# A change to a kernel

A Trainium2 kernel in raw Bass. Each change is traced through the code before it is run; then its result is given, and at the end why.

## The inputs

From the reference program:

~~~python
D_MODEL = 1024
BATCH = 1
SEQ = 256
DEPTH = 2
N_EVEN = (DEPTH + 1) // 2
N_ODD = DEPTH // 2
DN_ALPHA = (2.0 * DEPTH) ** 0.25
DN_BETA = (8.0 * DEPTH) ** -0.25
LN_EPS = 1e-5
NEG = -1e30
Q_BLOCK = 128
GM_WIDTH = D_MODEL // 2
GM_GROUPS = 4
GM_GROUP_DIM = GM_WIDTH // GM_GROUPS
GM_CHUNK = 128
MLA_HEADS = 8
MLA_NOPE = 64
MLA_ROPE = 32
MLA_V = 64
MLA_Q_RANK = D_MODEL // 4
MLA_KV_RANK = D_MODEL // 8
ROPE_BASE = 10000.0
AB_IN = 2 * GM_WIDTH + MLA_Q_RANK + MLA_KV_RANK + MLA_ROPE
AB_MIX = GM_WIDTH + MLA_HEADS * MLA_V
AB_SPLITS = (GM_WIDTH, 2 * GM_WIDTH, 2 * GM_WIDTH + MLA_Q_RANK,
             2 * GM_WIDTH + MLA_Q_RANK + MLA_KV_RANK)
NSA_HEADS = 16
NSA_GROUPS = 2
NSA_HPG = NSA_HEADS // NSA_GROUPS
NSA_DH = 64
NSA_CMP_LEN = 32
NSA_CMP_STRIDE = 16
NSA_CMP_HIDDEN = 256
NSA_SEL_LEN = 64
NSA_TOPK = 8
NSA_SEL_QBLOCK = 64
NSA_WINDOW = 512
NSA_BRANCHES = 3
NSA_KV = NSA_GROUPS * NSA_DH
C_MIX = NSA_HEADS * NSA_DH
NSA_FORCE = 1e4
MOE_GROUPS = 4
TOP_K = 2
def setup_inputs(seed=0):
    out = dict(first_inputs(seed))
    for name, value in second_inputs(seed + 1).items():
        if name != "x":
            out[name + "_2"] = value
    return out
def setup_inputs(seed=0):
    import zlib
    import numpy as np
    out = dict(_drawn_inputs(seed))
    spreads = {}
    factors = {'ab_gm_ln_b': 3.218,
     'ab_mla_q_norm': 4.335,
     'c_gate_b': 2.726,
     'mlstm_b_i_2': 45.608,
     'mlstm_norm_w_2': 3.019,
     'norm_xattn_w_2': 8.0,
     'norm_mem_w_2': 3.113,
     'norm_final_w_2': 8.411}
    for name, (base, spread) in spreads.items():
        noise = np.random.default_rng([zlib.crc32(name.encode()), seed]).standard_normal(out[name].shape)
        drawn = base * np.exp(spread * noise) if base else spread * noise
        out[name] = __import__('jax').numpy.asarray(drawn.astype(out[name].dtype))
    for name, factor in factors.items():
        out[name] = (out[name] * factor).astype(out[name].dtype)
    return out
~~~

## The kernel

This version passes the check below. Parts that the changes do not touch are left out, as marked.

~~~python
import math
from contextlib import ExitStack
import numpy as np
import concourse.bass as bass
from concourse import mybir
F32 = mybir.dt.float32
F32R = mybir.dt.float32r
I32 = mybir.dt.int32
U32 = mybir.dt.uint32
ALU = mybir.AluOpType
ACT = mybir.ActivationFunctionType
AX_X = mybir.AxisListType.X
P = 128
TOK = 256
TT = TOK // P
D = 1024
KD = D // P
# ... lines 18 to 22 left out
DN_ALPHA = (2.0 * DEPTH) ** 0.25
# ... lines 24 to 27 left out
        self.sem, self.count, self.base = sem, 0, 0
    def up(self, n=1):
        self.count += n
        return self.sem, n
# ... lines 32 to 34 left out
    def now(self):
        return self.sem, self.count
# ... lines 37 to 54 left out
    def next(self, src, split=False):
# ... lines 56 to 63 left out
    def take(self, pe, src):
        tile = self.next(src)
        pe.wait_ge(*tile.landed)
        return tile.whole
# ... lines 68 to 87 left out
def idle_products(c, pe, n, bank):
    for _ in range(n):
        c.nc.tensor.matmul(c.psum[:, bank, 0:TOK], c.ident[:, :], c.mask[:, :], start=True, stop=True)
# ... lines 91 to 97 left out
class Core:
# ... lines 99 to 115 left out
    def new_sem(self, name):
        return self.ctx.enter_context(self.nc.semaphore(name))
    def sig(self, name):
        if name not in self.signals:
            self.signals[name] = Signal(self.new_sem(name))
        return self.signals[name]
# ... lines 122 to 132 left out
    def join(self, pool=True):
# ... lines 134 to 137 left out
        def _(pe):
            pe.drain().then_inc(*s.up())
            pe.wait_ge(s.sem, total)
        @self.block.scalar
        def _(act):
            act.drain().then_inc(*s.up())
            act.wait_ge(s.sem, total)
        @self.block.vector
        def _(dve):
            dve.drain().then_inc(*s.up())
            dve.wait_ge(s.sem, total)
        if pool:
            @self.block.gpsimd
            def _(pool):
                pool.drain().then_inc(*s.up())
                pool.wait_ge(s.sem, total)
# ... lines 154 to 160 left out
    c.S, c.S_rounded = c.sb_twice("scores", [P, 2, 8, TOK])
    c.PT, c.PT_rounded = c.sb_twice("probs_turned", [P, 2, 512])
    c.diag = c.PT[:, :, :].rearrange("p j (t n) -> p j t n", n=P)[:, :, 0:TT]
    c.scaled = c.S[:, :, :, :].rearrange("p a b t -> p (a b t)")[:, 0:TT * D].rearrange("p (t d) -> p t d", d=D)
    c.neg_max, c.row_sum = c.sb("neg_max", [P, 2, 8]), c.sb("row_sum", [P, 2, 8])
    c.recip = c.sb("recip", [P, 8])
    c.stats, c.rstd = c.sb("norm_stats", [P, 4, 8, 2]), c.sb("norm_rstd", [P, 4, 8, 1])
    c.var, c.newton = c.sb("norm_var", [P, 4, 8, 1]), c.sb("norm_newton", [P, 8, 1])
    c.bn = c.sb("norm_parts", [P, 8, 2, 6])
    c.gain, c.bias = c.sb("gain", [P, D]), c.sb("bias", [P, D])
# ... lines 171 to 176 left out
    c.xs = (c.xh[:, :, :], xl[:, :, :])
# ... lines 178 to 194 left out
    def _(dve):
        nc.vector.memset(c.recip[:, 0:1], 0.0).then_inc(*primed.up())
    @c.block.scalar
    def _(act):
        act.dma_start(c.x[:, :, :], c.arg["x"][0].rearrange("(t p) d -> p t d", p=P)).then_inc(*x_landed.up(16))
        act.wait_ge(*primed.now())
        nc.scalar.activation(c.recip[:, 0:1], c.recip[:, 0:1], ACT.Copy)
        act.wait_ge(*x_landed.now())
# ... lines 203 to 206 left out
    def _(pool):
        for dst, src in items:
            pool.dma_start(dst, src, allow_slow_non_contiguous=True).then_inc(*landed.up(16))
# ... lines 210 to 212 left out
    def _(act):
        for dst, src in items:
            act.dma_start(dst, src, allow_slow_non_contiguous=True).then_inc(*landed.up(16))
        act.wait_ge(*landed.now())
def bcast(v, n=P):
    return v.partition_broadcast(n)
def transpose_stage(c, groups, join=True, before=None, first_bank=0, needs=None, name="blocks"):
    nc = c.nc
    turned, copied = c.sig(f"{name}_turned"), {"act": c.sig(f"{name}_copied_act"), "dve": c.sig(f"{name}_copied_dve"),
                                              "both": c.sig("turned_split")}
# ... lines 223 to 249 left out
    def _(act):
        copies(act, "act", lambda d, s: nc.scalar.activation(d, s, ACT.Copy))
    @c.block.vector
    def _(dve):
        copies(dve, "dve", nc.vector.tensor_copy)
# ... lines 255 to 265 left out
def rows_to_columns(c, src, dst, n, join=True):
# ... lines 267 to 276 left out
def norm_stage(c, items, join=True, done=None):
# ... lines 278 to 299 left out
    def _(act):
        for j, it in enumerate(items):
            n = it["src"].shape[1]
            act.wait_ge(*have_stats.at(j + 1))
            nc.scalar.activation(c.rstd[:, j, 0:n, :], c.var[:, j, 0:n, :], ACT.Sqrt).then_inc(*have_rstd.up())
# ... lines 305 to 318 left out
                    last = nc.vector.scalar_tensor_tensor(dst, dst, r, it["bias"], ALU.mult, ALU.add)
# ... lines 320 to 341 left out
    def _(act):
        if landed is not None:
            act.wait_ge(*landed)
        for t in range(TT):
            junk = c.psum[:, 4 * j + 2 * t:4 * j + 2 * t + 2, :].rearrange("p a b -> p (a b)")
            nc.scalar.activation(junk, src[:, t, :], ACT.Square, accum_out=c.stats[:, j, t, 0:1])
        act.drain().then_inc(*summed.up())
    @c.block.vector
    def _(dve):
        if landed is not None:
            dve.wait_ge(*landed)
        for t in range(TT):
            nc.vector.tensor_tensor(y[:, t, :], src[:, t, :], gain, ALU.mult)
        dve.wait_ge(*summed.now())
        nc.vector.tensor_scalar(var, ss, 1.0 / D, RMS_EPS, ALU.mult, ALU.add).then_inc(*rooted.up())
    @c.block.scalar
    def _(act):
        act.wait_ge(*rooted.now())
        nc.scalar.activation(r, var, ACT.Sqrt).then_inc(*rooted.up())
    @c.block.vector
    def _(dve):
        dve.wait_ge(*rooted.now())
        inverse_root(c, r, var, c.newton[:, 0:TT, :])
        for t in range(TT):
            nc.vector.tensor_scalar(c.diag[:, j, t, :], c.ident[:, :], c.rstd[:, j, t, :], None, ALU.mult)
        dve.drain().then_inc(*ready.up())
def rms_columns(c, parts, join=True):
    nc = c.nc
    turned, high, done = c.sig("rms_turned"), c.sig("rms_high"), c.sig("rms_split")
# ... lines 371 to 373 left out
    def _(pe):
        for g, (j, y, dst, k0, t) in enumerate(groups):
            pe.wait_ge(*c.sig(f"rms_diagonal_{j}").now())
            for i in range(4):
                last = nc.tensor.matmul(c.psum[:, bank(g), i * P:(i + 1) * P], y[:, t, (k0 + i) * P:(k0 + i + 1) * P],
                                        c.diag[:, j, t, :], start=True, stop=True)
            last.then_inc(*turned.up())
# ... lines 381 to 390 left out
    def _(act):
        copies(act, 0, lambda d, s: nc.scalar.activation(d, s, ACT.Copy))
    @c.block.vector
    def _(dve):
        copies(dve, 1, nc.vector.tensor_copy)
# ... lines 396 to 399 left out
    summed, rooted, done = c.sig("squares_summed_0"), c.sig("rms_root_0"), c.sig("rms_diagonal_0")
# ... lines 401 to 425 left out
    summed, rooted, done = c.sig("squares_summed_0"), c.sig("rms_root_0"), c.sig("rms_diagonal_0")
# ... lines 427 to 458 left out
    turned, high, done = c.sig("rms_turned"), c.sig("rms_high"), c.sig("rms_split")
# ... lines 460 to 476 left out
        self.xT, self.w, self.n0, self.width, self.who, self.take = xT, w, n0, width, who, take
        self.split = isinstance(xT, tuple)
# ... lines 479 to 516 left out
        columns = c.sig("rms_split")
# ... lines 518 to 540 left out
        self.fill, self.who, self.take, self.tiles = fill, who, take, []
# ... lines 542 to 550 left out
        self.src, self.who, self.take, self.tiles = src, who, take, None
# ... lines 552 to 563 left out
class Step:
    def __init__(self, who, run):
        self.who, self.run = who, run
def split(eng, name, tiles):
    for tile in tiles:
        if tile.s is not None and name not in tile.split_by:
            tile.round_high(eng) if name == "act" else tile.leave_low(eng)
            tile.split_by.add(name)
def claim(c, jobs):
    jobs = [x for x in jobs if not isinstance(x, Step)]
# ... lines 574 to 578 left out
    def _(act):
        split(act, "act", tiles)
    @c.block.vector
    def _(dve):
        split(dve, "dve", tiles)
def projection(c, jobs, join=True, then=None):
    taken = {"act": c.sig("results_taken_act"), "dve": c.sig("results_taken_dve")}
    order, jobs = jobs, [x for x in jobs if not isinstance(x, Step)]
# ... lines 587 to 600 left out
    def takes(eng, name):
        for job in order:
# ... lines 603 to 609 left out
            if job.who == name:
                eng.wait_ge(*job.ready)
                job.take(job.out(c, j % 4)).then_inc(*taken[name].up())
    @c.block.scalar
    def _(act):
        takes(act, "act")
    @c.block.vector
    def _(dve):
        takes(dve, "dve")
    if join:
# ... lines 620 to 626 stand in the diff
            third = c.sb("probs_third", [P, 512], ctx=ctx)[:, :]
    PT = [c.PT[:, 0, :], c.PT[:, 1, :], third]
    S = c.S[:, :, :, :].rearrange("p a (h b) t -> p (a h) b t", h=2)
    neg_max, row_sum = (x[:, :, :].rearrange("p a (h b) -> p (a h) b", h=2) for x in (c.neg_max, c.row_sum))
# ... lines 631 to 636 stand in the diff
    groups, of_unit = [], []
    for u, (j, h) in enumerate(units):
# ... lines 639 to 646 left out
    def _(pe):
        def scores(u):
            (j, h), nk = units[u], kts[units[u][0]] * P
            t, b = batches[j]
            if u >= 2:
                pe.wait_ge(*scaled.at(u - 1))
# ... lines 653 to 656 left out
        def turn(g):
            u, blocks = groups[g]
            pe.wait_ge(*probs.at(g + 1))
            if g >= 2:
                pe.wait_ge(*copied.at(g - 1))
# ... lines 662 to 664 left out
            last.then_inc(*turned.up())
        def pv(g):
# ... lines 667 to 669 left out
            pe.wait_ge(*copied.at(g + 1))
            if u >= 2:
                pe.wait_ge(*written.at(u - 1))
            for a, (i, s) in enumerate(blocks):
                at = i * dv
                wide = v(b, 4 * h + i, s)
# ... lines 676 to 683 stand in the diff
            u = groups[g][0]
            if g == of_unit[u][0] and u + AHEAD < len(units):
# ... lines 686 to 692 left out
    def _(act):
        def exps(u, part):
            j, h = units[u]
            nk, parts = kts[j] * P, len(of_unit[u])
            if part == 0:
                act.wait_ge(*maxed.at(u + 1))
            for i in range(part * 4 // parts, (part + 1) * 4 // parts):
                x = S[:, u % 4, place(i), 0:nk]
                last = nc.scalar.activation(x, x, ACT.Exp, scale=signs[u], bias=neg_max[:, u % 4, place(i):place(i) + 1],
# ... lines 702 to 707 stand in the diff
        for u in range(len(units)):
            mine = of_unit[u]
            more = len(of_unit[u + 1]) if gated is None and u + 1 < len(units) else 0
            for x, g in enumerate(mine):
                act.wait_ge(*turned.at(g + 1))
                if g >= PTS:
                    act.wait_ge(*pv_group.at(g - PTS + 1))
                nc.scalar.activation(PT[g % PTS], c.psum[:, 4 + g % 2, :], ACT.Copy).then_inc(*copied.up())
# ... lines 716 to 720 left out
    def _(dve):
# ... lines 722 to 747 left out
        def prepare(u):
# ... lines 749 to 762 left out
            elif gated is not None:
                nc.vector.scalar_tensor_tensor(dst, sc, scale, gated[0](t, nk), ALU.mult, ALU.mult).then_inc(*scaled.up())
                dve.wait_ge(*scaled.now())
                nc.vector.tensor_reduce(row_sum[:, u % 4, :], dst, AX_X, ALU.add).then_inc(*probs.up(len(of_unit[u])))
            elif signs[u] < 0:
# ... lines 768 to 770 left out
                dve.drain().then_inc(*scaled.up())
                maxed.up()
                dve.drain().then_inc(maxed.sem, 1)
            else:
                if bias is None:
                    nc.vector.tensor_scalar(dst, sc, scale, None, ALU.mult).then_inc(*scaled.up())
                else:
                    nc.vector.scalar_tensor_tensor(dst, sc, scale, bias(t, h, nk), ALU.mult, ALU.add).then_inc(*scaled.up())
                dve.wait_ge(*scaled.now())
                nc.vector.tensor_reduce(neg_max[:, u % 4, :], dst, AX_X, ALU.max, negate=True).then_inc(*maxed.up())
# ... lines 781 to 790 stand in the diff
        c.join()
GM_W, GM_G = 512, 4
MLA_H, MLA_NOPE, MLA_ROPE, MLA_V = 8, 64, 32, 64
MLA_QK = MLA_NOPE + MLA_ROPE
MLA_QR, MLA_KVR = 256, 128
ROPE_BASE = 10000.0
def causal_bias(c):
    def bias(t, h, nk):
# ... lines 799 to 806 left out
def post_norm(c, columns=True):
    done = c.sig("rows_normed")
    landed = c.sig("norm_params_landed").now()
    @c.block.vector
    def _(dve):
        dve.wait_ge(*landed)
    norm_stage(c, [dict(src=c.x[:, :, :], dst=c.x[:, :, :], kind="ln", eps=LN_EPS, gain=c.gain[:, :],
                        bias=c.bias[:, :])], join=False, done=done)
    if columns:
        transpose_stage(c, [([c.x[:, t, (k + i) * P:(k + i + 1) * P] for i in range(4)], c.xT[:, k:k + 4, t * P:(t + 1) * P],
                             "dve" if k else "act") for t in range(TT) for k in (0, 4)],
                        join=False, before=lambda g: done.at(g // 2 + 1))
    c.join()
def half_stats(c, h):
    def run(dve):
        dve.drain()
        for t in range(TT):
# ... lines 824 to 830 stand in the diff
    centred = c.S[:, 1, :, :].rearrange("p k t -> p (k t)").rearrange("p (t d) -> p t d", t=TT)
    landed = c.sig("norm_params_landed").now()
    have_var, have_root, have_scale = c.sig("router_norm_variance"), c.sig("router_norm_root"), c.sig("router_norm_scale")
    normed_act, normed_dve, turned = c.sig("router_rows_normed_act"), c.sig("router_rows_normed_dve"), c.sig("router_rows_turned")
    columns_act, columns_dve, done = c.sig("router_columns_act"), c.sig("router_columns_dve"), c.sig("rows_normed")
    halves = [slice(0, 512), slice(512, D)]
    @c.block.tensor
    def _(pe):
        idle_products(c, pe, 10 if halves_seen else 15, 4)
        for g in range(KD // 2):
# ... lines 841 to 847 left out
            last.then_inc(*turned.up())
# ... lines 849 to 851 left out
    def _(act):
        act.wait_ge(*have_var.at(1))
        nc.scalar.activation(rstd, var, ACT.Sqrt).then_inc(*have_root.up())
        act.wait_ge(*have_scale.at(1))
        for cols in halves:
            nc.scalar.activation(c.scaled[:, 0, cols], c.x[:, 0, cols], ACT.Identity, bias=shift[:, 0, :], scale=rstd[:, 0, :]).then_inc(*normed_act.up())
        act.wait_ge(*landed)
        for k in range(KD):
            if k not in ROUTER_DVE:
# ... lines 861 to 866 stand in the diff
            half_stats(c, h)(dve)
# ... lines 868 to 871 left out
        nc.vector.tensor_scalar(var, c.stats[:, 0, 0:TT, 1:2], LN_EPS, None, ALU.add).then_inc(*have_var.up())
# ... lines 873 to 880 stand in the diff
        dve.drain().then_inc(*have_scale.up())
        for cols in halves:
            nc.vector.tensor_scalar(c.scaled[:, 1, cols], c.x[:, 1, cols], rstd[:, 1, :], shift[:, 1, :], ALU.mult, ALU.add).then_inc(*normed_dve.up())
        centre(0)
        centre(1)
        for k in ROUTER_DVE:
            dve.wait_ge(*turned.at(k // 2 + 1))
            nc.vector.tensor_scalar(c.xT[:, k, :], column(k), c.gain_columns[:, k:k + 1], c.bias_columns[:, k:k + 1],
# ... lines 889 to 896 stand in the diff
    return c.sig("router_columns_act").at(k + 1)
# ... lines 898 to 950 left out
    def _(dve):
        for i in range(half):
            f = float(np.exp(np.float32(-math.log(ROPE_BASE)) * np.float32(i) / np.float32(half), dtype=np.float32))
            nc.vector.memset(freq[:, i:i + 1], f)
        nc.vector.memset(vrow[:, :, MLA_H * MLA_V:], 0.0)
        dve.drain()
# ... lines 957 to 1060 left out
    jobs = [
        Rows(c.xs, w_in, 1024, 416, "dve", lambda r: nc.vector.tensor_copy(low[:, :, :], r)),
        Step("dve", low_stats), Step("act", low_root), Step("dve", make_angles), Step("dve", low_finish),
        Rows(c.xs, w_in, 512, 512, "act", lambda r: nc.scalar.activation(v[:, :, :], r, ACT.Gelu_apprx_tanh)),
        Own(turn_low, "act", lambda r: nc.scalar.activation(lowT[:, :, :].rearrange("p k t -> p (k t)"),
                                                            r.rearrange("p a n -> p (a n)")[:, 0:3 * TOK], ACT.Copy)),
# ... lines 1067 to 1078 left out
    projection(c, jobs, join=False)
    keys_kept, queries_kept, values_kept, gated = taken_dve.at(3), taken_act.at(5), taken_act.at(6), taken_dve.at(4)
# ... lines 1081 to 1084 left out
    attention(c, [(t, 0) for t in range(TT)], MLA_H, MLA_V, ahead=ahead(),
              q=lambda t, b, i: qT[0:MLA_QK, i, t * P:(t + 1) * P], k=lambda b, i, nk: kT[0:MLA_QK, i, 0:nk],
              v=lambda b, i, s: vrow[:, s, i * MLA_V:i * MLA_V + P],
              out=lambda t, b: cat[:, t, GM_W:].rearrange("p (h d) -> p h d", h=MLA_H),
              scale=MLA_QK ** -0.5, bias=causal_bias(c), paired=False)
NSA_H, NSA_G, NSA_D = 16, 2, 64
NSA_HPG = NSA_H // NSA_G
CMP_LEN, CMP_STRIDE, CMP_HID = 32, 16, 256
NCMP = TOK // CMP_STRIDE - CMP_LEN // CMP_STRIDE + 1
# ... lines 1094 to 1096 left out
def nsa_mixer(c, cat, ctx, ahead):
# ... lines 1098 to 1149 left out
    def spread(i, copy):
        def take(r):
            for g in range(NSA_G):
                for a in range(2):
                    last = copy(kvT[a * 64:(a + 1) * 64, i, g, :], r[g * 64:(g + 1) * 64, 0, :])
            return last
# ... lines 1156 to 1162 left out
    def build(i):
        def run(dve):
# ... lines 1165 to 1178 left out
    def gate_logits(dve):
# ... lines 1180 to 1182 left out
    queries = [Cols(parts, w_in, j * 256, 256, "dve" if j % 2 else "act",
                    (dve_copy if j % 2 else act_copy)(qT[:, 2 * j:2 * j + 2, :])) for j in range(4)]
    projection(c, [
        Step("act", lambda act: nc.scalar.activation(c.xh[:, :, :], c.xT[:, :, :], ACT.Copy).then_inc(*high.up())),
        Step("dve", input_low),
        Rows(c.xT, w_in, at(3), NSA_KV, "act", act_copy(vs[:, :, 0:NSA_KV])),
        Rows(c.xT, w_in, at(5), NSA_KV + 3 * NSA_H, "dve", dve_copy(vwg[:, :, 0:NSA_KV + 3 * NSA_H])),
        Cols(parts, w_in, at(0), NSA_KV, "act", spread(0, lambda d, r: nc.scalar.activation(d, r, ACT.Copy))),
# ... lines 1191 to 1197 stand in the diff
        pe.wait_ge(*c.sig("blocks_padded").now())
        pe.wait_ge(*c.sig("mixer_params_landed").now())
        pe.wait_ge(*built.at(3))
        pe.wait_ge(*c.sig("results_taken_act").now())
        pe.wait_ge(*c.sig("results_taken_dve").now())
# ... lines 1203 to 1233 left out
    scored, softened, keyed = c.sig("cmp_scores"), c.sig("cmp_probs"), c.sig("cmp_keys")
    exped, in_exp = c.sig("cmp_exp"), c.sig("cmp_centred")
    turned, copied, out_ready, valued = c.sig("cmp_turned"), c.sig("cmp_copied"), c.sig("cmp_out"), c.sig("cmp_values")
# ... lines 1237 to 1251 left out
    def _(pe):
        pe.wait_ge(*keyed.at(1))
        for t in range(TT):
            for p in range(NSA_H // 2):
                last = nc.tensor.matmul(c.psum[:, t, 2 * p * NCMP:2 * p * NCMP + P], qT[:, p, t * P:(t + 1) * P],
                                        kc[:, 2 * p // NSA_HPG, :], start=True, stop=True)
            last.then_inc(*scored.up())
# ... lines 1259 to 1277 left out
    def _(act):
        act.wait_ge(*in_exp.at(1))
        nc.scalar.activation(sc[:, :, :, :], sc[:, :, :, :], ACT.Exp).then_inc(*exped.up())
# ... lines 1281 to 1286 stand in the diff
                                           sc[:, t, g * NSA_HPG:(g + 1) * NSA_HPG, :].rearrange("p h n -> p (h n)"), c.ident[:, :])
            last.then_inc(*turned.up())
        pe.wait_ge(*valued.at(1))
        for t in range(TT):
            pe.wait_ge(*copied.at(t + 1))
# ... lines 1292 to 1295 left out
    def _(act):
        for t in range(TT):
            act.wait_ge(*out_ready.at(2 * t + 1))
            nc.scalar.activation(oc[:, t, 0:512], c.psum[:, 2 * t, :], ACT.Copy).then_inc(*taken_act.up())
    @c.block.vector
    def _(dve):
        for t in range(TT):
            dve.wait_ge(*turned.at(t + 1))
            nc.vector.tensor_copy(pcT[:, t].rearrange("p g q -> p (g q)"), c.psum[0:stack, 4 + t, 0:TOK]).then_inc(*copied.up())
        for t in range(TT):
            dve.wait_ge(*out_ready.at(2 * t + 2))
            nc.vector.tensor_copy(oc[:, t, 512:], c.psum[:, 2 * t + 1, :]).then_inc(*taken_dve.up())
# ... lines 1308 to 1319 left out
    attention(c, [(t, (branch, g)) for g in range(NSA_G) for branch in range(2) for t in (1, 0)], NSA_HPG, NSA_D,
# ... lines 1321 to 1324 left out
              scale=NSA_D ** -0.5, bias=causal_bias(c), ahead=ahead(), weight=gate, then=add)
# ... lines 1326 to 1343 left out
    columns = c.sig("rms_split")
# ... lines 1345 to 1490 left out
    def _(dve):
        dve.wait_ge(*c.sig("router_params_landed").now())
        dve.wait_ge(*ready.at(1))
        if again is not None:
            m = again.shape[2]
            nc.vector.tensor_tensor(again, c.psum[:, 0:TT, 0:m], br[:, 0:m].unsqueeze(1).broadcast_to([P, TT, m]), ALU.add)
        c.dve(nc.vector.tensor_tensor(logits, c.psum[:, 0:TT, 0:n], br.unsqueeze(1).broadcast_to([P, TT, n]), ALU.add))
# ... lines 1498 to 1511 left out
        self.rows = c.xT[:, :, :].rearrange("p k t -> p (k t)")[:, 1024:2048]
        self.window_low, self.turned = c.sig("window_low_ready"), c.sig("hidden_turned")
# ... lines 1514 to 1517 left out
        self.base = {x: x.count for x in self.halves + (self.window_low, self.windowed, self.rows_act, self.rows_dve, self.rows_turned)}
# ... lines 1519 to 1528 left out
    def up(self, j):
        return self.gate(j) + 1
# ... lines 1531 to 1553 left out
        def third(j, between=None):
# ... lines 1555 to 1592 left out
        before = q - HIGHS if q >= HIGHS else q - HIGHS + 3 * self.chunks - self.per
# ... lines 1594 to 1747 left out
        self.rows = flat[:, 0:1024].rearrange("p (b f) -> p b f", b=2)
# ... lines 1749 to 1755 left out
        self.gate_made, self.rows_taken, self.turned = c.sig("small_gate_made"), c.sig("small_rows_taken"), c.sig("small_turned")
        self.squash_done, self.hidden_ready, self.written = c.sig("small_squashed"), c.sig("small_hidden"), c.sig("small_written")
# ... lines 1758 to 1760 left out
        self.base = {x: x.count for x in self.each}
# ... lines 1762 to 1774 left out
    def by_width(self, eng, x, i, small, wide, count=None):
# ... lines 1776 to 1953 left out
    def steps(self, eng, step, after_first=None):
# ... lines 1955 to 1983 left out
def split_rows(c, rows, ready=None):
# ... lines 1985 to 1988 left out
    def _(act):
        if ready is not None:
            act.wait_ge(*ready)
        nc.scalar.activation(high, rows, ACT.Copy).then_inc(*rounded.up())
# ... lines 1993 to 1996 left out
def sparse_experts(c, n, chunks, unroll, narrow, rows, oh, pw, gate, up, down, outT, alpha, ctx, params=(), meanwhile=None, rows_low=None, join=True):
    nc, ring = c.nc, c.ring
    width = SLOTS + TOK
    ahead = chunks == 1
# ... lines 2001 to 2022 left out
    joined, ranked, iotas, matrices = c.sig("members_ready"), c.sig("ranks_ready"), c.sig("slot_iota_ready"), c.sig("matrices_ready")
# ... lines 2024 to 2028 left out
    def _(pool):
        c.pool(nc.gpsimd.iota(iota_i, pattern=[[1, SLOTS]], base=0, channel_multiplier=0))
        nc.gpsimd.tensor_copy(iota, iota_i).then_inc(*iotas.up())
        nc.gpsimd.memset(xg[:, :, SLOTS:], 0.0)
        if params:
            pool.wait_ge(*c.sig("rows_normed").now())
            pool.wait_ge(*c.sig("router_columns_act").now())
# ... lines 2036 to 2099 left out
    hidden_ready, written = c.sig("hidden_ready"), c.sig("expert_written")
# ... lines 2101 to 2127 left out
        sem, count = full(tile)
# ... lines 2129 to 2135 left out
        count = eng.value_load(cnt_i[0:1, bass.ds(e, 1)], min_val=0, max_val=TOK)
# ... lines 2137 to 2161 left out
    def _(dve):
        dve.wait_ge(*spread_turned.now())
        nc.vector.tensor_copy(spread[:, 2:4, :].rearrange("p s t -> p (s t)"), c.psum[:, 7, :]).then_inc(spread_dve.sem, 1)
        for k in (0, 2, 6):
            dve.wait_ge(*gathered.at(k + 1))
            nc.vector.tensor_copy(xg[:, k, 0:SLOTS], c.psum[:, k, :])
            if k < 6:
                first_low(dve, k // 2)
    c.join()
    @c.block.tensor
    def _(pe):
        pe.wait_ge(*weighed.now())
        for s in range(SLOTS // P):
            ss = slice(s * P, (s + 1) * P)
            for t in range(TT):
                last = nc.tensor.matmul(c.psum[:, 7, s:s + 1], GW[:, t, ss], c.ones[:, 0:1], start=(t == 0), stop=(t == TT - 1))
        last.then_inc(*slots_summed.up())
# ... lines 2179 to 2183 left out
        def _(pe):
            small.tensor(pe)
        @c.block.scalar
        def _(act):
            small.scalar(act)
        @c.block.vector
        def _(dve):
            small.vector(dve, take_slot_weights)
# ... lines 2192 to 2194 left out
        def _(pe):
            for e in range(n):
                by_width(pe, 0, e, lambda w: way.tensor(pe, e, lambda: pe.wait_ge(*nth(written, e, 0, 0)), spare) if w == narrow
                         else way.wide_tensor(pe, e, wide_x, spare))
# ... lines 2199 to 2263 left out
    def _(act):
        for g in range(2 * (SLOTS // P)):
            s, h = g // 2, g % 2
            act.wait_ge(*slots_turned.at(g + 1))
            nc.scalar.activation(rows_high[:, s, h, :], c.psum[:, 4 + g % 4, :], ACT.Copy, scale=slot_w[:, s:s + 1]).then_inc(*slots_high.up())
# ... lines 2269 to 2291 left out
    def _(pool):
        c.nc.gpsimd.memset(wr[:, :, n:], 0.0).then_inc(*c.sig("router_padded").up())
# ... lines 2294 to 2311 left out
    def _(pool):
        nc.gpsimd.iota(iota_i[:, :], pattern=[[1, 8]], base=0, channel_multiplier=0).then_inc(*iotas.up())
    @c.block.vector
    def _(dve):
        nc.vector.memset(g8[:, :, :], -3e38)
        dve.wait_ge(*iotas.now())
        nc.vector.tensor_copy(iota[:, :], iota_i[:, :])
        dve.drain()
    parts, rows_low = split_rows(c, c.x[:, :, :], c.sig("rows_normed").at(2))
    logits_stage(c, wr, br[:, :], n, lg[:, :, :], g8[:, :, 0:MOE_G], column_ready=lambda k: router_column_ready(c, k))
    centred, exped = c.sig("router_centred"), c.sig("router_exp")
# ... lines 2323 to 2354 left out
    def _(act):
        act.wait_ge(*c.sig("router_centred").at(1))
        nc.scalar.activation(eg[:, :, :], eg[:, :, :], ACT.Exp)
        nc.scalar.activation(behind[:, :, :], behind[:, :, :], ACT.Exp)
        act.drain().then_inc(*exped.up())
# ... lines 2360 to 2386 left out
ML_H, ML_D, FX_H, FX_D = 4, 64, 8, 64
ML_W, CF_W, FX_W = ML_H * ML_D, D // 4, FX_H * FX_D
ML_K, CF_K = 4, 31
# ... lines 2390 to 2396 left out
    def _(act):
        nc.scalar.activation(c.var[:, 3, 0, :], c.ones[:, 0:1], ACT.Sqrt)
    @c.block.tensor
    def _(pe):
        idle_products(c, pe, idle, 0)
    for step in rms_steps(c, c.x, gain, c.scaled, c.sig("gain_landed").now(), lambda: c.sig("gain_landed").now(), junk) + \
# ... lines 2403 to 2409 left out
    jobs = [Job(c.xs, w, n0, width, None, None) for n0, width in spans]
    return jobs, claim(c, jobs)
def adopt(jobs, claims):
    jobs = [x for x in jobs if isinstance(x, Job)]
# ... lines 2414 to 2416 left out
def hybrid_buffers(c, layer, ctx):
    arg = c.arg
    sb = lambda name, shape, dt=F32: c.sb(f"h{layer}_" + name, shape, dt, ctx)
    NT = 2 * ML_W // P
# ... lines 2421 to 2427 left out
    qk, cf = sb("qk", [P, NT, TOK]), sb("cf", [P, 2, TOK])
    mw, mb = sb("mw", [P, NT, ML_K]), sb("mb", [P, NT])
    cw, cb = sb("cw", [P, 2, CF_K]), sb("cb", [P, 2])
    vo = sb("vo", [P, TT, 2 * ML_W])
    fq, fk, fv = sb("fq", [P, FX_H // 2, TOK]), sb("fk", [P, FX_H // 2, TOK]), sb("fv", [P, TT, FX_W + FX_D])
    gates, gb = sb("gates", [P, TT, 2 * ML_H + FX_H]), sb("gb", [P, 2 * ML_H + FX_H])
    norm_w, ln_w, ln_b = sb("norm_w", [P, ML_W]), sb("ln_w", [P, CF_W]), sb("ln_b", [P, CF_W])
# ... lines 2435 to 2450 left out
def hybrid_mixer(c, layer, cat, buffers, claims, ahead):
    nc, arg = c.nc, c.arg
    NT, NH = 2 * ML_W // P, ML_H + FX_H
    qk_in, qk, cf_in, cf, sg, mw, mb, cw, cb, vo, fq, fk, fv, \
        gates, gb, norm_w, ln_w, ln_b, lf, ab, F, A, dm, df, mneg, floor = buffers
# ... lines 2456 to 2469 left out
        def take(r):
            c.dve(nc.vector.tensor_copy(dst, r[:, :, 0:HV]))
            return nc.vector.tensor_copy(gates[:, :, g0:g1], r[:, :, HV:HV + g1 - g0])
# ... lines 2473 to 2524 left out
    def convolve(dve, taps, n, x, acc, wt, b):
        for k in taps:
            for i in range(n):
# ... lines 2528 to 2532 left out
                last.then_inc(*step.up())
    def convolve_qk(dve):
        dve.wait_ge(*padded.at(1))
# ... lines 2536 to 2543 left out
    def decay_exps(act):
        act.wait_ge(*max_ready.at(1))
        for t in range(TT):
            for pos in range(ML_H):
                d = decay(dm, ML_H, t)[:, pos, :]
                nc.scalar.activation(d, d, ACT.Exp, bias=mneg[:, t, pos:pos + 1])
# ... lines 2550 to 2556 stand in the diff
        Cols(c.xs, w, Z_FQ, 256, "act", scaled_copy(fq[:, 0:2, :])),
        Cols(c.xs, w, Z_FQ + 256, 256, "act", scaled_copy(fq[:, 2:4, :])),
        Cols(c.xs, w, Z_FQ + FX_W, 256, "act", cp(fk[:, 0:2, :])),
        Cols(c.xs, w, Z_FQ + FX_W + 256, 256, "act", cp(fk[:, 2:4, :])),
        Step("act", decay_exps),
        Rows(c.xs, w, Z_FQ + 2 * FX_W, HF, "act", cp(fv[:, :, 0:HF]))]
    jobs = [
# ... lines 2564 to 2579 left out
    def _(pool):
        pool.wait_ge(*c.sig("rms_turned").now())
    load_ahead(c, "gain_landed", [(c.bias[:, :], bcast(arg["norm_xattn_w_2"][layer])),
                                  (c.gain[:, :], bcast(arg["norm_mem_w_2"][layer]))])
    @c.block.gpsimd
    def _(pool):
        nc.gpsimd.memset(qk_in[:, :, 0:pad], 0.0)
        nc.gpsimd.memset(cf_in[:, :, 0:cpad], 0.0)
# ... lines 2588 to 2594 stand in the diff
              q=lambda t, b, i: fq[half(i), i // 2, t * P:(t + 1) * P], k=lambda b, i, nk: fk[half(i), i // 2, 0:nk],
# ... lines 2596 to 2614 stand in the diff
    conf = cat[:, :, ML_W:ML_W + CF_W]
    squares = c.scaled[:, 0, 0:TT * ML_W].rearrange("p (t d) -> p t d", t=TT)
    NR = TT * ML_H + TT
    var, rstd, newton = (x.rearrange("p j n a -> p (j n a)")[:, 0:NR] for x in (c.var[:, 0:2], c.rstd[:, 0:2], c.stats[:, 2:4]))
    turned, squared, summed, rooted = c.sig("conv_turned"), c.sig("heads_squared"), c.sig("variances_ready"), c.sig("variance_roots")
    normed, made, mixed = c.sig("conv_normed"), c.sig("conv_squashed"), c.sig("heads_mixed")
# ... lines 2621 to 2636 stand in the diff
                    last = nc.tensor.transpose(c.psum[:, 4 + x, (2 * j + t) * P:(2 * j + t + 1) * P],
                                               cat[:, t, (k + j) * P:(k + j + 1) * P], c.ident[:, :])
            last.then_inc(*columns.up())
    def result(x):
        return c.psum[:, 4 + x, :].rearrange("p (k t) -> p k t", k=2)
    @c.block.scalar
    def _(act):
# ... lines 2644 to 2651 stand in the diff
        act.wait_ge(*normed.at(1))
        nc.scalar.activation(conf, conf, ACT.Silu).then_inc(*made.up())
        take(2)
        take(3)
    @c.block.vector
    def _(dve):
        def take(x):
            dve.wait_ge(*high.at(x + 1))
            ks = slice(order[x], order[x] + 2)
            nc.vector.tensor_tensor(c.xl[:, ks, :], result(x), c.xh[:, ks, :].bitcast(F32), ALU.subtract).then_inc(*low.up())
        for t in range(TT):
            dve.wait_ge(*turned.at(t + 1))
# ... lines 2664 to 2675 left out
        nc.vector.tensor_tensor(hm, cat[:, :, 0:ML_W], norm_w[:, :].unsqueeze(1).broadcast_to([P, TT, ML_W]), ALU.mult)
        dve.wait_ge(*rooted.at(1))
        inverse_root(c, rstd, var, newton)
        for t in range(TT):
            at = TT * ML_H + t
            last = nc.vector.scalar_tensor_tensor(conf[:, t, :], conf[:, t, :], rstd[:, at:at + 1], ln_b[:, :], ALU.mult, ALU.add)
# ... lines 2682 to 2687 stand in the diff
    c.join()
XA_H, XA_D = 4, 128
XA_W = XA_H * XA_D
def cross_attention(c, layer, before, after):
    nc, arg = c.nc, c.arg
    with ExitStack() as ctx:
        sb = lambda name, shape, dt=F32: c.sb(f"x{layer}_" + name, shape, dt, ctx)
        rows, mem = sb("rows", [P, TT, D]), sb("mem", [P, TT, D])
# ... lines 2696 to 2701 left out
        queries = [Cols(c.xs, wq, 0, 256, "act", cp(qT[:, 0:2, :])), Cols(c.xs, wq, 256, 256, "dve", dcp(qT[:, 2:4, :]))]
        keys = [Cols(memT, wkv, 0, 256, "act", cp(kT[:, 0:2, :])), Cols(memT, wkv, 256, 256, "dve", dcp(kT[:, 2:4, :]))]
        values = [Rows(memT, wkv, 512, 512, "act", cp(v[:, :, :]))]
        columns = c.sig("rms_split")
# ... lines 2706 to 2708 left out
        projection(c, before[:1] + column_steps(c, 1, rows, memT, (4, 5, 6, 7), 0) + before[1:] + rms_steps(
            c, c.x, c.bias[:, :], c.scaled, c.sig("gain_landed").now(), lambda: c.sig("results_taken_dve").at(2), junk) + [
            Step("pe", lambda pe: pe.wait_ge(*columns.at(TT * 2)))] + keys + column_steps(c, 0, c.scaled, c.xs, (5, 7, 2, 3), TT * 2) + values + [
            Step("pe", lambda pe: pe.wait_ge(*columns.at(TT * 4)))] + queries)
# ... lines 2713 to 2715 left out
        jobs = residual_jobs(c, oT, arg["xattn_w_o_2"][layer], 1.0)
        attention(c, [(t, 0) for t in range(TT)], XA_H, XA_D, ahead=claim(c, jobs),
# ... lines 2718 to 2720 left out
                  scale=XA_D ** -0.5, bias=None, paired=False, causal=False)
        rows_to_columns(c, o, oT, XA_H)
# ... lines 2723 to 2729 stand in the diff
EXP2 = 8
def claim_dense_ffn(c):
    cols = lambda v: (lambda j: v.rearrange("(k p) (c f) -> c p k f", p=P, f=CH)[bass.ds(j, 1)].rearrange("a p k f -> (a p) k f"))
    rows = lambda v: (lambda j: v.rearrange("(c k p) n -> c p k n", p=P, k=2)[bass.ds(j, 1)].rearrange("a p k f -> (a p) k f"))
    arg = c.arg
    return claim_stream(c, FFC, cols(arg["ffn_w_gate_2"][0]), cols(arg["ffn_w_up_2"][0]), rows(arg["ffn_w_down_2"][0]))
def dense_ffn(c, start):
    with ExitStack() as ctx:
        claims, then = hybrid_claims(c, 1)
        stream_ffn(c, FFC, start, then, ctx)
    return claims
def flat_moe(c, layer):
    nc, arg = c.nc, c.arg
    with ExitStack() as ctx:
# ... lines 2744 to 2751 left out
        rows = outT[:, :, :].rearrange("p k s -> p (k s)")[:, 0:TT * D].rearrange("p (t d) -> p t d", t=TT)
# ... lines 2753 to 2755 left out
        def _(dve):
            for t in range(TT):
                nc.vector.tensor_scalar(rows[:, t, :], c.scaled[:, t, :], c.rstd[:, 0, t, :], None, ALU.mult)
        @c.block.gpsimd
        def _(pool):
            nc.gpsimd.memset(zero[:, :], 0.0)
            nc.gpsimd.memset(wr[:, :, EXP2:], 0.0).then_inc(*c.sig("router_padded").up())
            nc.gpsimd.iota(iota_i[:, :], pattern=[[1, 8]], base=0, channel_multiplier=0)
        c.join()
        @c.block.vector
        def _(dve):
            nc.vector.tensor_copy(iota[:, :], iota_i[:, :])
            dve.drain()
        parts, rows_low = split_rows(c, rows)
        @c.block.vector
        def _(dve):
            rows_low(dve)
# ... lines 2773 to 2795 left out
        def _(act):
            act.wait_ge(*c.sig("router_centred").at(1))
            nc.scalar.activation(e1[:, :, :], e1[:, :, :], ACT.Exp).then_inc(*exped.up())
# ... lines 2799 to 2871 left out
    def _(dve):
        dve.wait_ge(*landed)
        dve.drain()
        nc.vector.tensor_tensor(res[:, 0, :], c.x[:, 0, :], c.gain[:, :], ALU.mult).then_inc(*gained.up())
        dve.wait_ge(*summed.at(TT))
        nc.vector.tensor_scalar(var, c.stats[:, 0, 0:TT, 0:1], 1.0 / D, RMS_EPS, ALU.mult, ALU.add).then_inc(*rooted.up())
# ... lines 2878 to 2888 left out
    def _(dve):
        dve.wait_ge(*rooted.at(2))
        inverse_root(c, r, var, c.newton[:, 0:TT, :])
        dve.drain().then_inc(*ready.up())
        nc.vector.scalar_tensor_tensor(res[:, 1, :], c.x[:, 1, :], c.rstd[:, 0, 1, :], c.gain[:, :], ALU.mult, ALU.mult).then_inc(*scaled.up())
# ... lines 2894 to 2902 left out
def build(nc, arg, out):
    with ExitStack() as ctx:
# ... lines 2905 to 2910 left out
        def stages():
            for layer, mixer in enumerate((ab_mixer, nsa_mixer)):
                with ExitStack() as m:
                    cat = c.sb(f"cat{layer}", [P, TT, D], ctx=m)
                    jobs = residual_jobs(c, c.xs, arg[("ab_w_o", "c_w_o")[layer]][0], DN_ALPHA)
                    mixer(c, cat, m, lambda: claim(c, jobs))
                    load_ahead(c, "norm_params_landed", [(c.gain[:, :], bcast(arg["ln1_g"][layer])),
# ... lines 2918 to 2924 stand in the diff
                projection(c, jobs, join=False)
                norm_in_columns(c)
                claims = []
                def claim_hybrid():
                    jobs, tiles = hybrid_claims(c, 0)
                    claims.extend(jobs)
# ... lines 2931 to 2937 stand in the diff
                    cat = c.sb(f"cat{2 + layer}", [P, TT, D], ctx=m)
                    gain = c.gain[:, :]
                    if layer == 0:
                        gain = cat[:, 0, :]
                        load_ahead(c, "gain_landed", [(gain, bcast(arg["norm_mix_w_2"][0]))])
                        @c.block.tensor
                        def _(pe):
                            idle_products(c, pe, 18, 4)
# ... lines 2946 to 2948 left out
                    jobs = residual_jobs(c, c.xs, arg["w_out_2"][layer], 1.0)
# ... lines 2950 to 2980 left out
~~~

## The check

Each version is built for the chip and then run in the instruction-level simulator with its race detector on. The run must end, and the outputs must be finite and agree with the reference within bounds. A version can fail by a data race, a semaphore race, a deadlock, NaN or inf, wrong values, a read of memory that it has not written, or a refusal by the build. The simulator fills memory that was never written with NaN and refuses most reads of bytes that still belong to an earlier tile.

## Change 1, to the kernel above

~~~diff
--- before.py
+++ after.py
@@ -620,7 +620,7 @@
         c.join()
 def heads_position(i, n, paired):
     return i // 4 * 4 + 2 * (i % 2) + i % 4 // 2 if paired else i
-def attention(c, batches, n, dv, q, k, v, out, scale, bias, paired=True, causal=True, gated=None, join=True, ahead=(), weight=None, then=None, between={}, third=None, idle=0):
+def attention(c, batches, n, dv, q, k, v, out, scale, bias, paired=True, causal=True, gated=None, join=True, ahead=(), weight=None, then=None, between={}, third=None, idle=0, begin=None):
     nc = c.nc
     with ExitStack() as ctx:
         if third is None:
@@ -631,6 +631,9 @@
     scored, scaled, maxed = c.sig("scores_ready"), c.sig("scores_scaled"), c.sig("maxima_ready")
     probs, turned, copied = c.sig("probs_ready"), c.sig("probs_turned"), c.sig("turned_probs_copied")
     pv_group, written = c.sig("pv_group_done"), c.sig("outputs_written")
+    for x in (scored, scaled, maxed, probs, turned, copied, pv_group, written):
+        x.base = x.count
+    old_scaled, old_copied, old_groups, old_written = (x.now() for x in (scaled, copied, pv_group, written))
     kts = [t + 1 if causal else TT for t, _ in batches]
     quads = n // 4
     units = [(j, h) for j in range(len(batches)) for h in range(quads)]
@@ -676,8 +679,15 @@
                 last = nc.tensor.matmul(c.psum[:, 6 + u % 2, at:at + P], PT[g % PTS][:, a * P:(a + 1) * P],
                                         wide, start=(s == 0), stop=(s == kts[j] - 1))
             last.then_inc(*pv_group.up())
+        if begin:
+            begin(pe)
+        if old_scaled[1]:
+            pe.wait_ge(*old_scaled)
         for u in range(min(AHEAD, len(units))):
             scores(u)
+        if old_copied[1]:
+            pe.wait_ge(*old_copied)
+            pe.wait_ge(*old_written)
         idle_products(c, pe, 3, 4)
         for g in range(len(groups)):
             turn(g)
@@ -702,6 +712,8 @@
                                             accum_out=row_sum[:, u % 4, place(i):place(i) + 1])
             last.then_inc(*probs.up())
         split(act, "act", ahead[:1])
+        if old_groups[1]:
+            act.wait_ge(*old_groups)
         if gated is None:
             for part in range(len(of_unit[0])):
                 exps(0, part)
@@ -781,10 +793,10 @@
         for x in range(len(units) + 3):
             if x < len(units):
                 prepare(x)
-            if x == len(units) - 1:
-                split(dve, "dve", ahead)
             if x >= 3:
                 finish(x - 3)
+            if x == len(units):
+                split(dve, "dve", ahead)
             if x in between:
                 between[x](dve)
     if join:
@@ -824,7 +836,7 @@
             c.nc.vector.bn_stats(c.bn[:, t, h, :], c.x[:, t, h * 512:(h + 1) * 512])
     return run
 ROUTER_DVE = (6, 7)
-def norm_in_columns(c, halves_seen=1):
+def norm_in_columns(c, halves_seen=1, rows_later=False):
     nc = c.nc
     var, rstd = c.var[:, 0, 0:TT, :], c.rstd[:, 0, 0:TT, :]
     shift, mean = c.var[:, 1, 0:TT, :], c.stats[:, 0, 0:TT, 0:1]
@@ -861,6 +873,9 @@
                 act.wait_ge(*turned.at(k // 2 + 1))
                 nc.scalar.activation(c.xT[:, k, :], column(k), ACT.Identity, bias=c.bias_columns[:, k:k + 1],
                                      scale=c.gain_columns[:, k:k + 1]).then_inc(*columns_act.up())
+    def both_rows(dve):
+        for t in range(TT):
+            nc.vector.scalar_tensor_tensor(c.x[:, t, :], centred[:, t, :], rstd[:, t, :], c.bias[:, :], ALU.mult, ALU.add).then_inc(*done.up())
     @c.block.vector
     def _(dve):
         for h in range(halves_seen, 2):
@@ -873,8 +888,6 @@
         dve.wait_ge(*landed)
         def centre(t):
             nc.vector.scalar_tensor_tensor(centred[:, t, :], c.x[:, t, :], c.stats[:, 0, t, 0:1], c.gain[:, :], ALU.subtract, ALU.mult)
-        def rows(t):
-            nc.vector.scalar_tensor_tensor(c.x[:, t, :], centred[:, t, :], rstd[:, t, :], c.bias[:, :], ALU.mult, ALU.add).then_inc(*done.up())
         dve.wait_ge(*have_root.at(1))
         inverse_root(c, rstd, var, c.newton[:, 0:TT, :])
         c.dve(nc.vector.scalar_tensor_tensor(shift, mean, -1.0, rstd, ALU.mult, ALU.mult))
@@ -889,8 +902,9 @@
                                     ALU.mult, ALU.add).then_inc(*columns_dve.up())
         dve.drain()
         dve.wait_ge(*normed_act.at(2))
-        for t in range(TT):
-            rows(t)
+        if not rows_later:
+            both_rows(dve)
+    return both_rows
 def router_column_ready(c, k):
     if k in ROUTER_DVE:
         return c.sig("router_columns_dve").at(k - ROUTER_DVE[0] + 1)
@@ -1191,7 +1205,7 @@
         Cols(parts, w_in, at(1), NSA_KV, "dve", spread(1, nc.vector.tensor_copy)),
         Cols(parts, w_in, at(2), NSA_KV, "act", spread(2, lambda d, r: nc.scalar.activation(d, r, ACT.Copy))),
         Cols(parts, w_in, at(4), NSA_KV, "dve", spread(3, nc.vector.tensor_copy)),
-        build(0), queries[0], queries[1], build(1), queries[2], queries[3], Step("dve", gate_logits)], join=False)
+        build(0), queries[0], Step("dve", c.late_rows), queries[1], build(1), queries[2], queries[3], Step("dve", gate_logits)], join=False)
     pair = CMP_LEN // 2
     @c.block.tensor
     def _(pe):
@@ -1281,6 +1295,8 @@
     @c.block.tensor
     def _(pe):
         for t in range(TT):
+            if t == 0:
+                idle_products(c, pe, 10, 4)
             pe.wait_ge(*softened.at(t + 1))
             for g in range(NSA_G):
                 last = nc.tensor.transpose(c.psum[0:stack, 4 + t, g * P:(g + 1) * P],
@@ -2550,7 +2566,7 @@
         nc.scalar.activation(floor[:, :, :], mneg[:, :, :], ACT.Exp)
         act.wait_ge(*convolved.at(1))
         nc.scalar.activation(qk[:, :, :], qk[:, :, :], ACT.Silu)
-    bounds = (0, 4, 8, 12, 16, 22, 26, 28, CF_K)
+    bounds = (0, 4, 8, 12, 16, 20, 24, 26, 28, CF_K)
     glu = [Step("dve", gate_glu)] + [Step("dve", taps_glu(k0, k1)) for k0, k1 in zip(bounds, bounds[1:])]
     more = [
         Rows(c.xs, w, Z_V, HV, "act", cp(vo[:, :, 0:HV])),
@@ -2588,7 +2604,11 @@
         nc.gpsimd.memset(fv[:, :, FX_W:], 0.0)
         pool.drain().then_inc(*padded.up())
     projection(c, jobs, join=False)
-    c.join()
+    edges, copies = c.sig("results_taken_dve").now(), c.sig("results_taken_act").now()
+    def results(pe):
+        pe.wait_ge(*edges)
+        pe.wait_ge(*copies)
+        pe.wait_ge(*padded.now())
     half = lambda i: slice((i % 2) * 64, (i % 2) * 64 + 64)
     third = c.xT[:, 0:2, :].rearrange("p k t -> p (k t)")
     attention(c, [(t, 0) for t in range(TT)], FX_H, FX_D,
@@ -2596,19 +2616,21 @@
               v=lambda b, i, s: fv[:, s, i * FX_D:i * FX_D + P],
               out=lambda t, b: cat[:, t, ML_W + CF_W:].rearrange("p (h d) -> p h d", h=FX_H),
               scale=1.0, bias=lambda t, h, nk: decay(df, FX_H, t)[:, 4 * h:4 * h + 4],
-              between={1: glu[6].run, 2: glu[7].run}, third=third, ahead=ahead())
+              between={1: glu[6].run, 2: glu[7].run, 5: glu[8].run}, third=third, ahead=ahead(), begin=results, join=False)
+    fox_written = c.sig("outputs_written").now()
     og = vo[:, :, ML_W:]
     @c.block.scalar
     def _(act):
-        nc.scalar.activation(og, og, ACT.Sigmoid)
+        act.wait_ge(*edges)
+        nc.scalar.activation(og, og, ACT.Sigmoid).then_inc(*c.sig("heads_gated").up())
     attention(c, [(t, 0) for t in range(TT)], ML_H, ML_D,
               q=lambda t, b, i: qk[half(i), i // 2, t * P:(t + 1) * P], k=lambda b, i, nk: qk[half(i), 2 + i // 2, 0:nk],
               v=lambda b, i, s: vo[:, s, i * ML_D:i * ML_D + P],
               out=lambda t, b: cat[:, t, 0:ML_W].rearrange("p (h d) -> p h d", h=ML_H),
-              scale=ML_D ** -0.5, bias=None, between={1: glu[8].run}, third=third, idle=7,
+              scale=ML_D ** -0.5, bias=None, between={1: glu[9].run}, third=third, join=False,
               gated=(lambda t, nk: decay(dm, ML_H, t), lambda t: floor[:, t, :]))
-    hybrid_tail(c, cat, cf, vo, norm_w, ln_w, ln_b)
-def hybrid_tail(c, cat, cf, vo, norm_w, ln_w, ln_b):
+    hybrid_tail(c, cat, cf, vo, norm_w, ln_w, ln_b, step.now(), fox_written)
+def hybrid_tail(c, cat, cf, vo, norm_w, ln_w, ln_b, conv_done, fox_written):
     nc = c.nc
     hm, og = vo[:, :, 0:ML_W], vo[:, :, ML_W:]
     heads = lambda x: x.rearrange("p t (h d) -> p t h d", d=ML_D)
@@ -2621,16 +2643,22 @@
     columns, high, low = c.sig("columns_turned"), c.sig("columns_high"), c.sig("columns_low")
     order = (4, 6, 2, 0)
     ready = {4: None, 6: None, 2: made, 0: mixed}
+    scaled, copied, written = (c.sig(x).now() for x in ("scores_scaled", "turned_probs_copied", "outputs_written"))
     @c.block.tensor
     def _(pe):
+        pe.wait_ge(*conv_done)
+        pe.wait_ge(*scaled)
         for t in range(TT):
             for i in range(2):
                 last = nc.tensor.transpose(c.psum[:, t, i * P:(i + 1) * P], cf[:, i, t * P:(t + 1) * P], c.ident[:, :])
             last.then_inc(*turned.up())
+        pe.wait_ge(*copied)
+        pe.wait_ge(*fox_written)
         for x, k in enumerate(order):
             if ready[k] is not None:
                 if k == 2:
-                    idle_products(c, pe, 8, 2)
+                    idle_products(c, pe, 20, 2)
+                    pe.wait_ge(*written)
                 pe.wait_ge(*ready[k].at(1))
             for j in range(2):
                 for t in range(TT):
@@ -2644,8 +2672,9 @@
         def take(x):
             act.wait_ge(*columns.at(x + 1))
             nc.scalar.activation(c.xh[:, order[x]:order[x] + 2, :], result(x), ACT.Copy).then_inc(*high.up())
+        take(0)
+        act.wait_ge(*written)
         nc.scalar.activation(squares, cat[:, :, 0:ML_W], ACT.Square).then_inc(*squared.up())
-        take(0)
         act.wait_ge(*summed.at(1))
         nc.scalar.activation(rstd, var, ACT.Sqrt).then_inc(*rooted.up())
         take(1)
@@ -2682,6 +2711,7 @@
         dve.drain().then_inc(*normed.up())
         c.dve(nc.vector.tensor_tensor(heads(hm), heads(hm), rstd[:, 0:TT * ML_H].rearrange("p (t h) -> p t h", t=TT).unsqueeze(3).broadcast_to(
             [P, TT, ML_H, ML_D]), ALU.mult))
+        dve.wait_ge(*c.sig("heads_gated").now())
         nc.vector.tensor_tensor(cat[:, :, 0:ML_W], hm, og, ALU.mult).then_inc(*mixed.up())
         for x in range(4):
             take(x)
@@ -2723,7 +2753,7 @@
         landed, taken = c.sig("gain_landed").now(), c.sig("results_taken_dve")
         steps = [half_norm_steps(c, h, c.bias[:, :], landed, lambda h=h: taken.at(h + 1)) for h in range(2)]
         columns = column_steps(c, 0, c.scaled, c.xs, (4, 5, 6, 7), 0) if after else []
-        projection(c, jobs[:1] + steps[0] + jobs[1:] + [Step("pe", lambda pe: idle_products(c, pe, 9, 4))] + steps[1] + columns,
+        projection(c, jobs[:1] + steps[0] + jobs[1:] + [Step("pe", lambda pe: idle_products(c, pe, 14, 4))] + steps[1] + columns,
                    join=False, then=after)
 F2 = 2816
 FFC = F2 // CH
@@ -2918,7 +2948,12 @@
                                                          (c.bias[:, :], bcast(arg["ln1_b"][layer])),
                                                          (c.gain_columns[:, :], arg["ln1_g"][layer].rearrange("(k p) -> p k", p=P)),
                                                          (c.bias_columns[:, :], arg["ln1_b"][layer].rearrange("(k p) -> p k", p=P))])
-                    rows_to_columns(c, cat, c.xs, KD)
+                    rows_to_columns(c, cat, c.xs, KD, join=False)
+                    c.join(pool=False)
+                    joined = c.sig("stage_ended_without_pool").now()
+                    @c.block.gpsimd
+                    def _(pool):
+                        pool.wait_ge(*joined)
                 router_ctx = ExitStack()
                 router = hier_buffers(c, layer, router_ctx), router_ctx
                 jobs.insert(1, Step("dve", half_stats(c, 0)))
@@ -2931,7 +2966,7 @@
                     split_ahead(c, tiles)
                 hier_moe(c, layer, router, claim_hybrid if layer == DEPTH - 1 else None)
                 if layer < DEPTH - 1:
-                    norm_in_columns(c, halves_seen=0)
+                    c.late_rows = norm_in_columns(c, halves_seen=0, rows_later=True)
                     c.join()
             for layer in range(DEPTH):
                 with ExitStack() as m:
~~~

### Trace

1. Hunks in order.
- `attention` gains `begin=None`. Eight signals get `x.base = x.count`, and four old totals are taken with `now()`.
- PE: `begin`, then waits for old scaled; after the first scores, waits for old copied and old written. Banks 0-7 are concerned.
- ACT: waits for old pv groups before its first exps and PT copies.
- DVE: the `ahead` split moves from x = len-1 to x = len, after `finish`.
- `norm_in_columns`: the row writes become the closure `both_rows`, which may run later (c.x, centred in `c.S[:, 1]`, rstd, `c.bias`, signal rows_normed).
- NSA: `Step("dve", c.late_rows)` after queries[0]; ten idle products into bank 4 before the compressed transposes.
- Hybrid: `bounds` gains an entry; the join after the projection becomes `results`; both attentions lose their joins; the Sigmoid gains a signal.
- Tail: waits on conv_done, scaled, copied, fox_written and written; `take(0)` moves; a heads_gated wait is added.
- Idle counts 9 to 14 and 8 to 20. After `rows_to_columns`, a join without Pool plus a Pool wait.

2. Convolution pieces. The bounds (0,4,8,12,16,20,24,26,28,31) give nine tap ranges, so `glu` has indices 0 to 9. glu[5] is 16-20, glu[6] 20-24, glu[7] 24-26, glu[8] 26-28, glu[9] 28-31. Fox runs 6, 7 and 8 at x = 1, 2 and 5. It has n=8, so quads=2 and 4 units, and x covers 0..6; 5 is reached. ML has 2 units, x covers 0..4, and glu[9] runs at x=1. The old list used 6, 7 and 8 in the same places, so the unchanged job list should hold 0..5; its lines are left out. Every tap appears once under that reading.

3. Does fox read operands before they are written? `begin` makes PE wait on `edges`, `copies` and padded. The last ACT job is `Rows(... fv ...)`, placed after `Step("act", decay_exps)`. ScalarE is strict FIFO, so the last ACT increment follows the exps, floor and the Silu on qk. DVE touches df and S only after scored, which PE issues after those waits. All projection results are out of PSUM too, because both totals are taken after `projection`. The fv padding by Pool is closed by `pe.wait_ge(*padded.now())`.

4. ML following fox with no join, by banks. The score banks are rewritten by ML's first scores; `pe.wait_ge(*old_scaled)` follows DVE's last read of fox scores. Idle products and turns go to banks 4 and 5 after `old_copied`, ACT's last read there. The pv banks 6 and 7 follow `old_written`. Counts: `at(n)` in ML starts from the re-set base, so `scaled.at(1)` cannot be met by fox's four increments.

5. The same, in SBUF. ACT overwrites PT, including the third in `c.xT[:, 0:2, :]`, after `old_groups`, so fox's pv reads are finished. DVE rewrites S slot 0 in `prepare(0)`: it waits for ML's scored, and PE issued all fox turns before ML's scores. The PSUM page of the Trainium skill states that matmuls start and complete in program order, so scored implies those reads ended. row_sum slots written by fox's ACT accumulators are likewise behind probs, then turn, then scored.

6. Can ML's pv read gate columns in flight? `vo[:, s, i*64:i*64+128]` with i=3 covers 192..319, and og begins at 256. ACT rewrites og by Sigmoid. The Sigmoid precedes ML's PT copies on ACT's queue and pv waits `copied.at(g + 1)`, so the write is before the read. The Sigmoid itself waits `edges` for any DVE-made part. DVE's final product waits heads_gated.

7. Tail on PE. Transposes of cf go to banks 0 and 1 after conv_done (the printed `last.then_inc(*step.up())` sits inside the tap loop) and after ML's scaled. Columns 4 and 6 cover cat 512..1023, exactly the fox part (ML_W+CF_W = 512); fox_written is waited on, and copied frees banks 4 and 5. For k=2 the idle products use bank 2, already free by scaled; `pe.wait_ge(*written)` precedes the first write of bank 6. k=0 waits mixed. No bank is reused early.

8. Tail on ACT and DVE, looking for a cycle. ACT's take(0) needs columns 1, which needs conv_done, copied and fox_written, all produced by earlier code. ACT then waits written, from DVE's ML finishes, which precede the tail on DVE. Squares go into `c.scaled[:, 0, ...]`, S slot 0, whose last reader was ML's turn, before written. DVE's middle lines are left out. Its `rooted.at(1)` wait and the variances need ACT's squares; the product into hm is printed before that wait and reads cat that DVE itself wrote. Is hm's write to vo after ML's pv reads? DVE's own finishes waited for pv's results. The read-after-write on cat rests on a wait for squared in lines 2664-2675, needed to form the variances, and squared follows written. PE's made comes from ACT after take(1), whose columns PE sends before that wait. No cycle.

9. The moved split. For x = len, finish(len-3) comes first, then the split, then the last two finishes. ACT may need PE's pv of the last unit, which waits `written.at(len-2)`, the finish now placed before the split. With 2 units no pv waits on written. For `finish(len-3)` the move only relaxes order.

10. late_rows. It reads centred, rstd and `c.bias`; the next printed load of `c.bias` is after the NSA mixer, whose attention ends with its join. The write of c.x follows `normed_act.at(2)`, still waited in the norm. rows_normed reaches its total inside the projection, before the next norm. Printed NSA code takes columns from c.xT, not c.x. Whether `build(0)` or `input_low` uses `c.S[:, 1]` as scratch is not printed; attention's own use of S comes after the projection.

11. Bank 4 idle in the compressed branch. PE has earlier waited built and both results_taken, and keyed before the scores into banks 0 and 1. The values' copy is waited on only later (`valued.at(1)`), and its bank lies in left-out lines. The following transposes use bank 4 without waiting for valued, so bank 4 is free at least by softened; whether earlier cannot be read. It stays an open, possible PSUM conflict.

12. Join without Pool. Buffers of the mixer are released and router buffers made after it; Pool waits `joined`, and PE, ACT and DVE each drain into that join. It holds if the join's signal bears the name "stage_ended_without_pool"; lines 134-137 are left out. Pool's norm parameter loads are awaited through norm_params_landed.

13. Weighing. No printed line gives a fault. The riskiest new access is ML overwriting fox's PSUM and PT without a join; it is closed by `pe.wait_ge(*old_scaled)`, `old_copied`, `old_written` and `act.wait_ge(*old_groups)`. Left over are the idle bank 4 and the life of centred, either of which would show as a race or wrong values. The forecast is a pass.

Verdict before the run: it passes the check (chance of passing: 75 in 100).

### Result

The version passed the check. It also gave the right result on a Trainium2 chip.

## Why change 1 passed

A near version failed with a data race:

~~~text
RaceCondition: Single-core race (core 0)
WRITE(r0_wr) without proper synchronization with prior op READ(cat0) which is PE instruction #290, but this WRITE is only synchronized with PE instructions through #289. The current op is SDMA packets on SWDGE queue 0 (qPoolDynamic) engines 0,1,2,3,4,5,6,7,8,9,10,11,12,13,14,15 (#10 on engine 0).
Prior Instruction I-829 :  PE Matmult out=[dt.float32@psum_set:[[4096, 128], [1, 128]]] in=[dt.float32@ident_set:[[128, 128], [1, 128]], dt.float32@cat0_set:[[2048, 128], [1, 128]]] start_tensor_calc=True stop_tensor_calc=True is_transpose=True tile_size=(128, 128) tile_position=(0, 0) 
[cut]
~~~

From that version to this one:

~~~diff
--- before.py
+++ after.py
@@ -682,9 +682,11 @@
         if begin:
             begin(pe)
-        pe.wait_ge(*old_scaled)
+        if old_scaled[1]:
+            pe.wait_ge(*old_scaled)
         for u in range(min(AHEAD, len(units))):
             scores(u)
-        pe.wait_ge(*old_copied)
-        pe.wait_ge(*old_written)
+        if old_copied[1]:
+            pe.wait_ge(*old_copied)
+            pe.wait_ge(*old_written)
         idle_products(c, pe, 3, 4)
         for g in range(len(groups)):
@@ -711,5 +713,6 @@
             last.then_inc(*probs.up())
         split(act, "act", ahead[:1])
-        act.wait_ge(*old_groups)
+        if old_groups[1]:
+            act.wait_ge(*old_groups)
         if gated is None:
             for part in range(len(of_unit[0])):
@@ -2948,4 +2951,8 @@
                     rows_to_columns(c, cat, c.xs, KD, join=False)
                     c.join(pool=False)
+                    joined = c.sig("stage_ended_without_pool").now()
+                    @c.block.gpsimd
+                    def _(pool):
+                        pool.wait_ge(*joined)
                 router_ctx = ExitStack()
                 router = hier_buffers(c, layer, router_ctx), router_ctx
~~~

When the layer's `ExitStack` closes, `cat` gives up its bytes, and `hier_buffers` then takes new ones. In the near version the Pool queue writes `r0_wr` there by DMA while PE still reads `cat0`. The message names both ends: the SWDGE write on `qPoolDynamic`, and PE instruction #290, I-829, a transpose of `cat0`. That is one of the transposes of `rows_to_columns`. The write was ordered with PE only through #289.

The near version already had `join=False` and `c.join(pool=False)`. PE, ACT and DVE drain there and wait for each other, but nothing holds Pool. The diff adds `joined = c.sig("stage_ended_without_pool").now()` and `pool.wait_ge(*joined)` before `hier_buffers`. Pool then issues no router load until the drains of all three engines have counted, so I-829 is finished.

In the kernel before change 1, `rows_to_columns(c, cat, c.xs, KD)` kept its default join, whose Pool part ends with `pool.wait_ge(s.sem, total)`. The new form drops Pool's own drain and keeps its wait.

The rule, from the code and the message, is that a queue writing into released bytes must be ordered, by a wait or a join, after the last users of the old buffer on other engines. The lines that issue the DMA into `r0_wr` are not printed; the message supplies that write.

The trace in hindsight. Step 12 decided it: it saw the buffers change hands and closed on Pool waiting `joined`. It did not name a Pool DMA writing over `cat`, and step 13 ranked the joinless second attention as riskier.

Step 2 is false in "The old list used 6, 7 and 8 in the same places": the old fox call used 6 and 7, and the old `glu[8]` ran in the ML call, where `glu[9]` runs now. The nine ranges are right.

Steps 2, 5, 8, 10, 11 and 12 leaned on left-out lines, and step 4 on the unseen `at`. The simulator's pass settles the doubts over bank 4, `centred` and the signal's name for the checker; the chip run gave the right result.

To carry over. When a join is narrowed to leave one queue out just before buffers are released and reallocated, check that this queue still waits for the last readers of the old buffer before its first DMA into the new one.
